# Rework of the kernel tail: last half of the second layer norm, interleaved with the deferred mLSTM state product of one head

A Trainium2 kernel in Tile, reviewed for correctness before it was run.

## The reference

~~~python
import jax, jax.numpy as jnp
from jax import lax
import numpy as np
D_MODEL = 1024
BATCH = 1
SEQ = 512
DEPTH = 1
DEC_BATCH = 8
DEC_SEQ = 1
PAST_LEN = 4096
PAGE_SIZE = 128
N_META = 16
CHUNK = 128
ML_HEADS = 4
ML_DK = D_MODEL // ML_HEADS
ML_DV = D_MODEL // ML_HEADS
RT_HEADS = 4
RT_DK = D_MODEL // RT_HEADS
RT_DV = D_MODEL // RT_HEADS
ML_W = ML_HEADS * ML_DV
RT_W = RT_HEADS * RT_DV
D_FF = ((-(-8 * D_MODEL // 3) + 255) // 256) * 256
ROPE_BASE = 10000.0
ALPHA = (2 * DEPTH) ** 0.25
BETA = (8 * DEPTH) ** -0.25
LN_EPS = 1e-5
SPLIT_SIZES = (ML_HEADS * ML_DK, ML_HEADS * ML_DK, ML_W, ML_W, ML_HEADS, ML_HEADS,
               RT_HEADS * RT_DK, RT_HEADS * RT_DK, RT_W, RT_W, D_MODEL, D_MODEL)
D_IN = sum(SPLIT_SIZES)
kernel_name = "mlstm_retention_gated_hybrid_step"
def _starts():
    return [int(s) for s in np.cumsum((0,) + SPLIT_SIZES)]
def layer_norm(x, g, b):
    xf = x.astype(jnp.float32)
    mu = jnp.mean(xf, axis=-1, keepdims=True)
    var = jnp.mean(jnp.square(xf - mu), axis=-1, keepdims=True)
    return ((xf - mu) * lax.rsqrt(var + LN_EPS) * g.astype(jnp.float32) + b.astype(jnp.float32)).astype(x.dtype)
def to_heads(t, n_heads):
    b_, l_, _ = t.shape
    return t.reshape(b_, l_, n_heads, -1).transpose(0, 2, 1, 3)
def head_norm_merge(h, g):
    n_heads, d = h.shape[1], h.shape[3]
    mu = jnp.mean(h, axis=-1, keepdims=True)
    var = jnp.mean(jnp.square(h - mu), axis=-1, keepdims=True)
    h = (h - mu) * lax.rsqrt(var + LN_EPS) * g.astype(jnp.float32).reshape(n_heads, 1, d)
    b_, _, l_, _ = h.shape
    return h.transpose(0, 2, 1, 3).reshape(b_, l_, n_heads * d)
def rotary(t, pos):
    d = t.shape[-1]
    inv = ROPE_BASE ** (-jnp.arange(0, d, 2, dtype=jnp.float32) / d)
    ang = pos[:, None] * inv[None, :]
    cos, sin = jnp.cos(ang), jnp.sin(ang)
    t1, t2 = t[..., : d // 2], t[..., d // 2:]
    return jnp.concatenate([t1 * cos - t2 * sin, t1 * sin + t2 * cos], axis=-1)
def mlstm_step(carry, xs):
    C, n, m = carry
    q, k, v, logi, logf = xs
    L = q.shape[2]
    b = jnp.cumsum(logf, axis=-1)
    causal = jnp.tril(jnp.ones((L, L), dtype=bool))
    dmat = jnp.where(causal, b[..., :, None] - b[..., None, :] + logi[..., None, :], -jnp.inf)
    inter = b + m[..., None]
    m_t = jnp.maximum(inter, jnp.max(dmat, axis=-1))
    w_intra = jnp.exp(dmat - m_t[..., None])
    w_inter = jnp.exp(inter - m_t)
    s = jnp.einsum('bhtd,bhsd->bhts', q, k) * w_intra
    num = (w_inter[..., None] * jnp.einsum('bhtd,bhde->bhte', q, C)
           + jnp.einsum('bhts,bhse->bhte', s, v))
    den = w_inter * jnp.einsum('bhtd,bhd->bht', q, n) + jnp.sum(s, axis=-1)
    h = num / jnp.maximum(jnp.abs(den), jnp.exp(-m_t))[..., None]
    b_last = b[..., -1]
    g_s = b_last[..., None] - b + logi
    m_new = jnp.maximum(b_last + m, jnp.max(g_s, axis=-1))
    w_s = jnp.exp(g_s - m_new[..., None])
    w_c = jnp.exp(b_last + m - m_new)
    C_new = w_c[..., None, None] * C + jnp.einsum('bhs,bhsd,bhse->bhde', w_s, k, v)
    n_new = w_c[..., None] * n + jnp.einsum('bhs,bhsd->bhd', w_s, k)
    return (C_new, n_new, m_new), h
def retention_step(S, xs):
    q, k, v = xs
    L = q.shape[2]
    lg = jnp.log1p(-jnp.exp2(-5.0 - jnp.arange(RT_HEADS, dtype=jnp.float32)))
    t = jnp.arange(L, dtype=jnp.float32)
    causal = t[:, None] >= t[None, :]
    decay = jnp.where(causal[None], jnp.exp((t[:, None] - t[None, :])[None] * lg[:, None, None]), 0.0)
    scores = jnp.einsum('bhtd,bhsd->bhts', q, k) * decay[None]
    o = (jnp.einsum('bhts,bhse->bhte', scores, v)
         + jnp.exp((t + 1.0)[None, :] * lg[:, None])[None, :, :, None] * jnp.einsum('bhtd,bhde->bhte', q, S))
    w = jnp.exp((L - 1.0 - t)[None, :] * lg[:, None])
    S_new = jnp.exp(L * lg)[None, :, None, None] * S + jnp.einsum('hs,bhsd,bhse->bhde', w, k, v)
    return S_new, o
def run_prompt(step, carry, xs):
    lead = jax.tree_util.tree_map(lambda a: a[:, :, :N_META], xs)
    carry, h_lead = step(carry, lead)
    def to_chunks(a):
        b_, h_, l_ = a.shape[:3]
        a = a[:, :, N_META:].reshape(b_, h_, (l_ - N_META) // CHUNK, CHUNK, *a.shape[3:])
        return jnp.moveaxis(a, 2, 0)
    carry, h_rest = lax.scan(step, carry, jax.tree_util.tree_map(to_chunks, xs))
    h_rest = jnp.moveaxis(h_rest, 0, 2)
    h_rest = h_rest.reshape(h_rest.shape[0], h_rest.shape[1], -1, h_rest.shape[-1])
    return carry, jnp.concatenate([h_lead, h_rest], axis=2)
def run_single(step, carry, xs):
    return step(carry, xs)
def token_mix(x, pos, run, ml_state, rt_state, w_in, b_in, ml_norm_g, rt_norm_g, w_out):
    f32 = jnp.float32
    proj = x @ w_in + b_in
    st = _starts()
    (mq, mk, mv, mo, mi, mf, rq, rk, rv, rg, ga, gb) = jnp.split(proj, st[1:-1], axis=-1)
    q = to_heads(mq, ML_HEADS).astype(f32)
    k = to_heads(mk, ML_HEADS).astype(f32) * (ML_DK ** -0.5)
    v = to_heads(mv, ML_HEADS).astype(f32)
    logi = mi.astype(f32).transpose(0, 2, 1)
    logf = jax.nn.log_sigmoid(mf.astype(f32)).transpose(0, 2, 1)
    ml_state, h_a = run(mlstm_step, ml_state, (q, k, v, logi, logf))
    h_a = head_norm_merge(h_a, ml_norm_g) * jax.nn.sigmoid(mo.astype(f32))
    rq_h = rotary(to_heads(rq, RT_HEADS).astype(f32), pos)
    rk_h = rotary(to_heads(rk, RT_HEADS).astype(f32), pos) * (RT_DK ** -0.5)
    rv_h = to_heads(rv, RT_HEADS).astype(f32)
    rt_state, h_b = run(retention_step, rt_state, (rq_h, rk_h, rv_h))
    h_b = head_norm_merge(h_b, rt_norm_g) * jax.nn.silu(rg.astype(f32))
    merged = jax.nn.sigmoid(ga.astype(f32)) * h_a + jax.nn.sigmoid(gb.astype(f32)) * h_b
    return merged.astype(x.dtype) @ w_out, ml_state, rt_state
def swiglu(x, w_gate, w_up, w_down):
    return (jax.nn.silu(x @ w_gate) * (x @ w_up)) @ w_down
def trunk(x, pos, run, ml_states, rt_states, w_in, b_in, ml_norm_g, rt_norm_g, w_out,
          ln1_g, ln1_b, w_gate, w_up, w_down, ln2_g, ln2_b):
    out_ml, out_rt = [], []
    for l in range(DEPTH):
        mix, ml_s, rt_s = token_mix(x, pos, run, ml_states[l], rt_states[l], w_in[l], b_in[l],
                                    ml_norm_g[l], rt_norm_g[l], w_out[l])
        x = layer_norm(ALPHA * x + mix, ln1_g[l], ln1_b[l])
        x = layer_norm(ALPHA * x + swiglu(x, w_gate[l], w_up[l], w_down[l]), ln2_g[l], ln2_b[l])
        out_ml.append(ml_s)
        out_rt.append(rt_s)
    C = jnp.stack([s[0] for s in out_ml])
    n = jnp.stack([s[1] for s in out_ml])
    m = jnp.stack([s[2] for s in out_ml])
    S = jnp.stack(out_rt)
    return x, C, n, m, S
def setup_inputs(seed: int = 0) -> dict:
    key = jax.random.key(seed)
    ks = jax.random.split(key, 24)
    f32 = jnp.float32
    st = _starts()
    col_scale = jnp.ones((D_IN,), f32)
    col_scale = col_scale.at[st[2]:st[3]].set(BETA).at[st[8]:st[9]].set(BETA)
    w_in = jax.random.normal(ks[0], (DEPTH, D_MODEL, D_IN), f32) * (D_MODEL ** -0.5) * col_scale
    b_in = jax.random.normal(ks[1], (DEPTH, D_IN), f32) * 0.02
    f_bias = jnp.linspace(3.0, 6.0, ML_HEADS, dtype=f32) + 0.1 * jax.random.normal(ks[2], (DEPTH, ML_HEADS), f32)
    b_in = b_in.at[:, st[5]:st[6]].set(f_bias)
    return {
        "x_prompt": jax.random.normal(ks[3], (BATCH, SEQ, D_MODEL), f32),
        "x_sample": jax.random.normal(ks[4], (DEC_BATCH, DEC_SEQ, D_MODEL), f32),
        "state_mlstm_C": jax.random.normal(ks[5], (DEPTH, DEC_BATCH, ML_HEADS, ML_DK, ML_DV), f32) * 0.1,
        "state_mlstm_n": jax.random.normal(ks[6], (DEPTH, DEC_BATCH, ML_HEADS, ML_DK), f32) * 0.1,
        "state_mlstm_m": jax.random.normal(ks[7], (DEPTH, DEC_BATCH, ML_HEADS), f32),
        "state_ret_S": jax.random.normal(ks[8], (DEPTH, DEC_BATCH, RT_HEADS, RT_DK, RT_DV), f32) * 0.1,
        "meta_tokens": jax.random.normal(ks[9], (N_META, D_MODEL), f32),
        "w_in": w_in,
        "b_in": b_in,
        "ml_norm_g": 1.0 + 0.02 * jax.random.normal(ks[10], (DEPTH, ML_W), f32),
        "rt_norm_g": 1.0 + 0.02 * jax.random.normal(ks[11], (DEPTH, RT_W), f32),
        "w_out": jax.random.normal(ks[12], (DEPTH, D_MODEL, D_MODEL), f32) * (D_MODEL ** -0.5) * BETA,
        "ln1_g": 1.0 + 0.02 * jax.random.normal(ks[13], (DEPTH, D_MODEL), f32),
        "ln1_b": 0.02 * jax.random.normal(ks[14], (DEPTH, D_MODEL), f32),
        "w_gate": jax.random.normal(ks[15], (DEPTH, D_MODEL, D_FF), f32) * (D_MODEL ** -0.5) * BETA,
        "w_up": jax.random.normal(ks[16], (DEPTH, D_MODEL, D_FF), f32) * (D_MODEL ** -0.5) * BETA,
        "w_down": jax.random.normal(ks[17], (DEPTH, D_FF, D_MODEL), f32) * (D_FF ** -0.5) * BETA,
        "ln2_g": 1.0 + 0.02 * jax.random.normal(ks[18], (DEPTH, D_MODEL), f32),
        "ln2_b": 0.02 * jax.random.normal(ks[19], (DEPTH, D_MODEL), f32),
    }
def reference(x_prompt, x_sample, state_mlstm_C, state_mlstm_n, state_mlstm_m, state_ret_S,
              meta_tokens, w_in, b_in, ml_norm_g, rt_norm_g, w_out,
              ln1_g, ln1_b, w_gate, w_up, w_down, ln2_g, ln2_b):
    f32 = jnp.float32
    meta = jnp.broadcast_to(meta_tokens.astype(x_prompt.dtype)[None], (BATCH, N_META, D_MODEL))
    xp = jnp.concatenate([meta, x_prompt], axis=1)
    pos_p = jnp.arange(N_META + SEQ, dtype=f32)
    ml0 = [(jnp.zeros((BATCH, ML_HEADS, ML_DK, ML_DV), f32), jnp.zeros((BATCH, ML_HEADS, ML_DK), f32),
            jnp.zeros((BATCH, ML_HEADS), f32)) for _ in range(DEPTH)]
    rt0 = [jnp.zeros((BATCH, RT_HEADS, RT_DK, RT_DV), f32) for _ in range(DEPTH)]
    yp, p_C, p_n, p_m, p_S = trunk(xp, pos_p, run_prompt, ml0, rt0, w_in, b_in, ml_norm_g, rt_norm_g, w_out,
                                   ln1_g, ln1_b, w_gate, w_up, w_down, ln2_g, ln2_b)
    y_prompt = yp[:, N_META:]
    pos_s = PAST_LEN + jnp.arange(DEC_SEQ, dtype=f32)
    mls = [(state_mlstm_C[l].astype(f32), state_mlstm_n[l].astype(f32), state_mlstm_m[l].astype(f32))
           for l in range(DEPTH)]
    rts = [state_ret_S[l].astype(f32) for l in range(DEPTH)]
    y_sample, s_C, s_n, s_m, s_S = trunk(x_sample, pos_s, run_single, mls, rts, w_in, b_in, ml_norm_g, rt_norm_g,
                                         w_out, ln1_g, ln1_b, w_gate, w_up, w_down, ln2_g, ln2_b)
    return (y_prompt, y_sample, p_C, p_n, p_m, p_S, s_C, s_n, s_m, s_S)
_first_inputs = setup_inputs
def setup_inputs(seed=0):
    import zlib
    import numpy as np
    out = dict(_first_inputs(seed))
    spreads = {}
    factors = {'ml_norm_g': 8.0,
     'rt_norm_g': 8.0,
     'ln1_g': 2.73,
     'ln1_b': 2.852,
     'ln2_g': 2.829,
     'ln2_b': 2.842}
    for name, (base, spread) in spreads.items():
        noise = np.random.default_rng([zlib.crc32(name.encode()), seed]).standard_normal(out[name].shape)
        drawn = base * np.exp(spread * noise) if base else spread * noise
        out[name] = __import__('jax').numpy.asarray(drawn.astype(out[name].dtype))
    for name, factor in factors.items():
        out[name] = (out[name] * factor).astype(out[name].dtype)
    return out
_narrow_inputs = setup_inputs
def setup_inputs(seed=0):
    out = dict(_narrow_inputs(seed))
    wider = {'ml_norm_g': 5.39, 'rt_norm_g': 4.79, 'ln2_g': 3.23, 'ln2_b': 3.18}
    for name, times in wider.items():
        mean = out[name].mean()
        out[name] = (mean + times * (out[name] - mean)).astype(out[name].dtype)
    return out
_drawn_inputs = setup_inputs
def setup_inputs(seed=0):
    import zlib
    import numpy as np
    out = dict(_drawn_inputs(seed))
    spreads = {}
    factors = {}
    for name, (base, spread) in spreads.items():
        noise = np.random.default_rng([zlib.crc32(name.encode()), seed]).standard_normal(out[name].shape)
        drawn = base * np.exp(spread * noise) if base else spread * noise
        out[name] = __import__('jax').numpy.asarray(drawn.astype(out[name].dtype))
    for name, factor in factors.items():
        out[name] = (out[name] * factor).astype(out[name].dtype)
    return out
~~~

## The kernel before

This version passed the check below.

Parts that the change does not touch are left out, as marked.

~~~python
from collections import defaultdict
from contextlib import ExitStack
import numpy as np
import concourse.bass as bass
import concourse.tile as tile
from concourse import mybir
F32 = mybir.dt.float32
F32R = mybir.dt.float32r
I32 = mybir.dt.int32
AF = mybir.ActivationFunctionType
ALU = mybir.AluOpType
AX = mybir.AxisListType
PSUM = bass.MemoryType.PSUM
DRAM = bass.MemoryType.DRAM
D = 1024
NM = 16
T = 528
NB = 8
NT = T + NB
NQ = NT - NM
H = 4
FF = 22
ALPHA = 2 ** 0.25
EPS = 1e-5
STILE = []
# ... lines 26 to 31 left out
SW = _off
MID = 256
MIDC = (slice(256, 512), slice(656, 912))
DT = MID + NM
SEC = {"mq": 0, "mk": 1, "mv": 2, "mo": 3, "rq": 4, "rk": 5, "rv": 6, "rg": 7, "ga": 8, "gb": 9}
STREAM = [("mv", 0), ("mv", 1), ("mk", 0), ("mk", 1), ("mq", 0), ("mq", 1),
          ("rv", 0), ("rv", 1), ("rk", 0), ("rk", 1), ("rq", 0), ("rq", 1),
          ("mo", 0), ("ga", 0), ("mo", 1), ("ga", 1), ("rg", 0), ("rg", 1), ("gb", 0), ("gb", 1)]
NS = len(STREAM)
WIDE = ("mk", "mv", "rk", "rv")
C_BIN = 0
C_GML = C_BIN + H * NS
C_GRT = C_GML + 8
C_LN = C_GRT + 8
C_RW = C_LN + 32
C_BG = C_RW + 20
C_RS = C_BG + 1
C_N = C_RS + 8
WARM = 7
# ... lines 51 to 59 left out
def body(nc, tc, a, o):
    ctx = ExitStack()
    V = nc.vector
    G = nc.gpsimd
    A = nc.scalar
    PE = nc.tensor
    SP = nc.sync
    const = ctx.enter_context(tc.tile_pool(name="const", bufs=1))
    wp = ctx.enter_context(tc.tile_pool(name="w", bufs=3))
    dram = ctx.enter_context(tc.tile_pool(name="dram", bufs=1, space=DRAM))
    pmain = ctx.enter_context(tc.tile_pool(name="pmain", bufs=2, space=PSUM))
    paux = ctx.enter_context(tc.tile_pool(name="paux", bufs=2, space=PSUM))
# ... lines 72 to 76 left out
    def stt(out, x, s, y, op0, op1, **kw):
        V.scalar_tensor_tensor(out, x, s, y, op0=op0, op1=op1, **kw)
    def ts(out, x, s1, op0, s2=None, op1=None):
        if op1 is None:
            V.tensor_scalar(out, x, s1, None, op0=op0)
# ... lines 82 to 102 left out
    def aux():
        return paux.tile([128, 512], F32, name="aux")
    def acc():
        return paux.tile([128, 512], F32, name="acc")
    cols = const.tile([128, C_N], F32, name="cols")
    ident = const.tile([128, 128], F32, name="ident")
    ones = const.tile([128, 128], F32, name="ones")
    onesR = const.tile([128, 2], F32R, name="onesR")
    nhalf = const.tile([128, 8], F32, name="nhalf")
    G.memset(nhalf, -0.5)
    onesD = const.tile([128, 128], F32, name="onesD")
# ... lines 114 to 117 left out
    NU = a["wall"].shape[0]
    state = {"loaded": 0, "split": 0}
    def load_units(upto):
        while state["loaded"] < min(upto, NU):
            u = state["loaded"]
            raw[u] = wp.tile([128, 1024], F32, name="raw")
            SP.dma_start(raw[u], a["wall"][u])
            state["loaded"] += 1
    def split_units(upto):
        while state["split"] < min(upto, NU):
# ... lines 128 to 130 left out
            else:
                h = wp.tile([128, 1024], F32R, name="wH")
                l = wp.tile([128, 1024], F32R, name="wL")
            start(split_g(h, l, raw.pop(u)))
            wH[u], wL[u] = h, l
            state["split"] += 1
    def mm3(out, lh, ll, rh, rl, start, stop):
        PE.matmul(out, ll, rh, start=start, stop=False)
        PE.matmul(out, lh, rl, start=False, stop=False)
# ... lines 140 to 149 left out
    def run_step(st, side=None):
        if st.first:
            tick()
            flush()
            drv["ps"] = pmain.tile([128, 2, 512], F32, name="pp")
# ... lines 155 to 174 left out
    def run_pair(ks, rhs, lo, n, evac, side=None):
        tick()
        flush()
        ps = pmain.tile([128, 2, 512], F32, name="pp")
# ... lines 179 to 191 left out
    def root(pool, v, shape):
        r = pool.tile(shape, F32, name="nr")
# ... lines 194 to 196 left out
    mgd = dram.tile([128, 2, 4, NQ], F32, name="mgd")
    right = tc.alloc_tile_pool(name="mg", bufs=1, side="right")
    mgH = right.tile([128, 4, NQ], F32R, name="mgH")
    mgL = right.tile([128, 4, NQ], F32R, name="mgL")
    keep = tc.alloc_tile_pool(name="keep", bufs=1, side="right")
    sm = tc.alloc_tile_pool(name="sm", bufs=2, side="right")
    pa = ExitStack()
    wk = pa.enter_context(tc.tile_pool(name="wk", bufs=1))
    xp = pa.enter_context(tc.tile_pool(name="x", bufs=1))
    rows_p = tc.alloc_tile_pool(name="rows", bufs=1, side="right")
    xH = xp.tile([128, 8, NT], F32R, name="xH")
    xL = xp.tile([128, 8, NT], F32R, name="xL")
    def wt(name, shape, bufs, dt=F32):
        return (keep if name in ("tmp", "sg") else wk).tile(shape, dt, name=name, bufs=bufs)
    cs = wk.tile([128, 2, NT], F32, name="cs")
    gc = wk.tile([128, 3, 5, H], F32, name="gc")
    dsc = keep.tile([128, 3, H, NB], F32, name="dsc")
    nst = keep.tile([128, H, 2, NB], F32, name="nst")
    pnout = keep.tile([128, H, 2], F32, name="pnout")
    kH = wk.tile([128, 2, T], F32R, name="kH")
    kL = wk.tile([128, 2, T], F32R, name="kL")
    qH = wk.tile([128, 2, 512], F32R, name="qH")
    qL = wk.tile([128, 2, 512], F32R, name="qL")
    vH = wk.tile([128, 4, 258], F32R, name="vH")
    vL = wk.tile([128, 4, 258], F32R, name="vL")
    sH = wk.tile([128, SW], F32R, name="sH")
    sL = wk.tile([128, SW], F32R, name="sL")
    sw = wk.tile([128, SW], F32, name="sw")
    natr = keep.tile([128, 4, 256], F32, name="natr")
    ST = ((0, 16), (32, 48), (64, 80))
    vst = wk.tile([80, 4, 258], F32R, name="vst")
    kst = wk.tile([80, 256], F32R, name="kst")
    tri = wk.tile([80, 4, 128], F32R, name="tri")
# ... lines 230 to 238 left out
    wg = rows_p.tile([128, 8, 8], F32, name="wg")
    wgs = rows_p.tile([128, 8, 72], F32R, name="wgs")
    G.memset(wgs.bitcast(F32), 0.0)
    min_ = rows_p.tile([4, NB], F32, name="min")
    xs = [wt("raw2", [128, 2, NT], 4) for _ in range(4)]
    for u in range(2):
        raw[u] = wp.tile([128, 1024], F32, name="raw")
        wH[u] = wp.tile([128, 1024], F32R, name="wH")
        wL[u] = wp.tile([128, 1024], F32R, name="wL")
    state["loaded"] = state["split"] = 2
    warm = const.tile([128, 4], F32, name="warm")
# ... lines 250 to 268 left out
    first_ps = [pmain.tile([128, 2, 512], F32, name="pp") for _ in range(2)]
    gps = [aux(), aux()]
    GT = [(j, min(128, NT - 128 * j)) for j in range(5)]
# ... lines 272 to 296 left out
    gd = dram.tile([H, T], F32, name="gd")
    dd = dram.tile([1, 3 * H * NB], F32, name="dd")
    gs = {}
    def gate_in():
        li = rows_p.tile([8, NT], F32, name="li")
# ... lines 302 to 313 left out
        f = rows_p.tile([128, 5, 4], F32, name="gf")
# ... lines 315 to 318 left out
    def gate_logs():
        f = gs["f"]
        u, z, z2, p = (rows_p.tile([128, 5, 4], F32, name=n) for n in ("gu", "gz", "gz2", "gp"))
# ... lines 322 to 333 left out
    def gate_tr():
        f = gs["f"]
        lf = rows_p.tile([4, NT], F32, name="lf")
# ... lines 337 to 346 left out
    def gate_rows():
        li, f = gs["li"][0:4], gs["lf"]
        B, av, g, m, on, ws = (rows_p.tile([4, T], F32, name=n) for n in ("B", "av", "g", "m", "on", "ws"))
# ... lines 350 to 356 left out
        ngt = rows_p.tile([4, 1], F32, name="ngt")
# ... lines 358 to 361 left out
    def gate_rows2():
# ... lines 363 to 365 left out
        G.dma_start(o["pm"], m[:, T - 1:T])
        act(en, m, AF.Exp, scale=-1.0)
        ts(en, en, 1e18, ALU.min)
        tt(en, en, en, ALU.mult)
        ts(en, en, EPS, ALU.mult)
        yield
        yield
        dr = rows_p.tile([4, 3, NB], F32, name="dr")
        mm = rows_p.tile([4, NB], F32, name="mm")
        mn = rows_p.tile([4, NB], F32, name="mn")
        tt(mm, f[:, T:], min_, ALU.add)
        tt(mn, mm, li[:, T:], ALU.max)
        G.dma_start(o["dm"], mn)
        tt(dr[:, 0], mm, mn, ALU.subtract)
        tt(dr[:, 1], li[:, T:], mn, ALU.subtract)
        ts(dr[:, 2], mn, -1.0, ALU.mult)
        act(dr, dr, AF.Exp)
        yield
        ts(dr[:, 1], dr[:, 1], 1.0 / 16, ALU.mult)
        ts(dr[:, 2], dr[:, 2], 1e18, ALU.min)
        tt(dr[:, 2], dr[:, 2], dr[:, 2], ALU.mult)
        ts(dr[:, 2], dr[:, 2], EPS, ALU.mult)
        G.dma_start(dd.rearrange("o (s h b) -> (o h) s b", s=3, h=H), dr)
        G.dma_start(dsc.rearrange("p s h b -> p (s h b)"), dd.to_broadcast([128, 3 * H * NB]))
    def gate_cols(which):
        ps = aux()
        for s in which:
            src = gs[("av", "ws", "en")[s]]
            for j in range(4 if s == 2 else 5):
                lo, n = (NM + 128 * j, 128) if s == 2 else (128 * j, STILE[j][0])
                c = (s * 5 + j) * 4
                PE.transpose(ps[:n, c:c + 4], src[:, lo:lo + n], ident[:4, :4])
        pv = ps[:, 0:60].rearrange("p (s j h) -> p s j h", s=3, j=5)
        for s in which:
# ... lines 400 to 404 left out
    def lt(name, shape, bufs, dt=F32):
        if "p" not in late:
            rows_p.release()
            late["p"] = tc.alloc_tile_pool(name="late", bufs=1, side="right")
        return late["p"].tile(shape, dt, name=name, bufs=bufs)
    def nat(br):
        if br == "r":
            return natr
        if "nat" not in late:
            late["nat"] = lt("natm", [128, 4, 256], 1)
        return late["nat"]
# ... lines 416 to 421 left out
    def ev_raw(h, b, sec, dt):
        br = sec[0]
        wide = sec in WIDE
        def go(ps):
# ... lines 426 to 432 left out
            act(r[:, dt, lo:].rearrange("p (a b) -> p a b", a=2), ps[:, :, :w], AF.Identity, bias=bcol(h, b))
            if dt == 1 and sec not in ("rk", "rq"):
                dcols(h, sec, r)
            if sec == "mk":
# ... lines 437 to 440 left out
    def dcols(h, sec, r):
        d = tiles[h]
        br = sec[0]
        if sec[1] == "v":
            d["dc" + br] = sm.tile([128, 3, 2, NB], F32, name="dc")
        V.tensor_copy(d["dc" + br][:, "qkv".index(sec[1])], r[:, :, T:])
    def rotary(h, sec, part):
# ... lines 448 to 454 left out
        if part < 4:
            i = part - 2
            w = wt("tmp", [128, NT], 3)
            tt(w[:, lo:], r[:, 1, lo:], (s, c)[i], ALU.mult)
            tt(x[:, i, lo:], x[:, i, lo:], w[:, lo:], (ALU.subtract, ALU.add)[i])
            return
        i = part - 4
# ... lines 462 to 467 left out
    def ev_gate(h, b, sec, dt):
        def go(ps):
# ... lines 470 to 478 left out
            elif sec == "rg":
                t = wt("sg", [128, NQ], 4)
                stt(t.rearrange("p (a b) -> p a b", a=2), ps[:, :, :260], bcol(h, b),
                    sg.rearrange("p (a b) -> p a b", a=2), ALU.add, ALU.mult)
                d["sB", dt] = t
            else:
                tt(d["sB", dt], d["sB", dt], sg, ALU.mult)
        return go
    def transposed(src, js):
        ps = aux()
        for i, j in enumerate(js):
            m = STILE[j][0]
            for dt in range(2):
                PE.transpose(ps[:m, i * 256 + dt * 128:i * 256 + dt * 128 + 128],
                             src[:, dt, 128 * j:128 * j + m], ident)
        return ps
    def v_tr(h, br, js):
# ... lines 496 to 499 left out
        if js == (4,):
            act(vst[0:16, 3, 0:256], ps[:16, :256])
            yield
            tt(vst[64:80, 3, 0:256], ps[:16, :256], vst[0:16, 3, 0:256].bitcast(F32), ALU.subtract)
            G.dma_start(vst[32:48, :, 0:256], vst[0:16, :, 0:256])
            return
        c = slice(js[0], js[0] + n)
        act(vH[:m, c, 0:256], x)
        yield
        tt(vL[:m, c, 0:256], x, vH[:m, c, 0:256].bitcast(F32), ALU.subtract)
        lo = max(js[0], 1)
        for (p, q), src in ((ST[0], vH), (ST[2], vL)):
            G.dma_start(vst[p:q, lo - 1:c.stop - 1, 0:256], src[0:16, lo:c.stop, 0:256])
    def k_tr(h, br, js):
# ... lines 514 to 521 left out
        if js == (4,):
            for p, q in (ST[0], ST[2]):
                act(kst[p:q], ps[:16, :256], AF.Copy, scale=w(4))
            yield
            stt(kst[32:48], ps[:16, :256], w(4), kst[0:16].bitcast(F32), ALU.mult, ALU.subtract)
            return
        kwH = wt("kwH", [128, 2, 256], 2, F32R)
        kwL = wt("kwL", [128, 2, 256], 2, F32R)
        d["kwt", js[0]] = (kwH, kwL)
        for i, j in enumerate(js):
            d["kw", j] = (kwH[:, i], kwL[:, i])
            act(kwH[:m, i], ps[:m, i * 256:(i + 1) * 256], AF.Copy, scale=w(j))
        yield
        for i, j in enumerate(js):
            stt(kwL[:m, i], ps[:m, i * 256:(i + 1) * 256], w(j), kwH[:m, i].bitcast(F32), ALU.mult, ALU.subtract)
    def kv_mm(h, br, js):
        d = tiles[h]
        mid = br == "r" and js[0] == 2
        if js[0] == 0 or mid:
            d["acc"] = [acc(), acc()]
        for j in js:
            for dt in range(2):
                c = slice(dt * 128, (dt + 1) * 128)
                out = d["acc"][dt][:, :258]
                if j == 4:
                    PE.matmul(out, kst[:, c], vst[:, 3, :], start=False, stop=True)
                else:
                    kwH, kwL = d["kw", j]
                    mm3(out, kwH[:, c], kwL[:, c], vH[:, j, :], vL[:, j, :], j == 0 or mid and j == 2, br == "r" and j == 1)
    def kv_mid(h):
        for dt in range(2):
            act(sH[:, MIDC[dt]], tiles[h]["acc"][dt][:, :256])
        yield
        for dt in range(2):
            c = MIDC[dt]
            tt(sL[:, c], tiles[h]["acc"][dt][:, :256], sH[:, c].bitcast(F32), ALU.subtract)
    LATE = 1
    kvd = dram.tile([128, 4, 4, 258], F32, name="kvd")
    kve = dram.tile([80, 2, 258], F32, name="kve")
    def kv_save(h, br, js):
        if js == (4,):
            G.dma_start(kve[:, 0, :256], kst.bitcast(F32))
            G.dma_start(kve[:, 1], vst[:, 3, :].bitcast(F32))
            return
        c = slice(js[0], js[0] + 2)
        for i in range(2):
            G.dma_start(kvd[:, i, c, :256], tiles[h]["kwt", js[0]][i].bitcast(F32))
        for i, x in ((2, vH), (3, vL)):
            G.dma_start(kvd[:, i, c], x[:, c].bitcast(F32))
    def kv_load(pool):
        m = pool.tile([128, 4, 4, 258], F32R, name="kvm")
        e = pool.tile([80, 2, 258], F32R, name="kve")
        for i in range(4):
            n = 256 if i < 2 else 258
            SP.dma_start(m[:, i, :, :n].bitcast(F32), kvd[:, i, :, :n])
        SP.dma_start(e[:, 0, :256].bitcast(F32), kve[:, 0, :256])
        SP.dma_start(e[:, 1].bitcast(F32), kve[:, 1])
        return m, e
    def kv_late(m, e, ps, dt):
        c = slice(dt * 128, (dt + 1) * 128)
        for j in range(4):
            mm3(ps[:, dt, :258], m[:, 0, j, c], m[:, 1, j, c], m[:, 2, j, :], m[:, 3, j, :], j == 0, False)
        PE.matmul(ps[:, dt, :258], e[:, 0, c], e[:, 1, :], start=False, stop=True)
    def kv_out(h, br):
        d = tiles[h]
        out = o["pC"] if br == "m" else o["pS"]
        for dt in range(2):
            t = wt("tmp", [128, NT], 3)[:, :256]
            ps = d["acc"][dt]
            if br == "r":
                tt(t, ps[:, 0:256], sH[:, MIDC[dt]].bitcast(F32), ALU.add)
                tt(t, t, sL[:, MIDC[dt]].bitcast(F32), ALU.add, G)
            else:
                act(t, ps[:, 0:256])
                act(pnout[:, h, dt:dt + 1], ps[:, 256:257])
            G.dma_start(out[h, dt * 128:(dt + 1) * 128, :], t)
    def gload(h):
        d = tiles[h]
        d["G"] = wt("GD", [128, 2 * DT], 1)[:, :512]
        SP.dma_start(d["G"], gd[h:h + 1, NM:].to_broadcast([128, 512]))
    def dload(h):
        d = tiles[h]
        d["D"] = wt("GD", [128, 2 * DT], 1)
        SP.dma_start(d["D"], a["dtab"][h])
    def w_make(h, j):
        m, oc, off = STILE[j]
        n = 512 - oc
        act(sw[:m, off:off + n], tiles[h]["G"][:m, oc:], AF.Exp, bias=gc[:m, 0, j, h:h + 1], scale=-1.0)
        w = sw[:m, off:off + (112 if j == 0 else m)]
        G.affine_select(out=w, in_=w, pattern=[[1, 112 if j == 0 else m]], compare_op=ALU.is_ge, fill=0.0,
                        base=NM if j == 0 else 0, channel_multiplier=-1)
    def scores(h, br, j):
# ... lines 614 to 616 left out
        for dt in range(2):
            c = slice(128 * j, 128 * j + m)
            mm3(ps[:m, :n], kH[:, dt, c], kL[:, dt, c], qH[:, dt, oc:oc + n], qL[:, dt, oc:oc + n], dt == 0, dt == 1)
        x = sw[:m, off:off + n]
        if br == "m":
# ... lines 622 to 637 left out
        if j:
            tt(tri[32:48, j - 1, 112:], x[0:16, 0:16], tri[0:16, j - 1, 112:].bitcast(F32), ALU.subtract)
        if j < 4:
            tt(sL[:, off:off + n], x, sH[:, off:off + n].bitcast(F32), ALU.subtract)
    def pv(h, br, i):
        d = tiles[h]
        if i == 0:
            d["sum"] = sm.tile([128, 4], F32, name="sum")
            d["den"] = sm.tile([128, 4], F32, name="den")
        ps = acc()
        n = 258 if br == "m" else 256
        mid = br == "r" and i > 1
        if mid:
            for dt in range(2):
                c = slice(128 * i, 128 * i + 128)
                mm3(ps[:, :n], qH[:, dt, c], qL[:, dt, c], sH[:, MIDC[dt]], sL[:, MIDC[dt]], dt == 0, False)
        for j in range(2 if mid else 0, i + 1):
            m, oc, off = STILE[j]
            c = slice(off + 128 * i - oc, off + 128 * i - oc + 128)
            mm3(ps[:, :n], sH[:, c], sL[:, c], vH[:, j, :n], vL[:, j, :n], j == 0, False)
        PE.matmul(ps[:, :n], tri[:, i, :], vst[:, i, :n], start=False, stop=True)
        c = C_RS + 2 * h + i - 2
        act(nat(br)[:, i, :], ps[:, :256], accum_out=d["sum"][:, i:i + 1],
            **({"scale": cols[:, c:c + 1]} if mid else {}))
        if br == "m":
            V.tensor_copy(d["den"][:, i:i + 1], ps[:, 256:257])
    def head_norm(h, br):
        d = tiles[h]
        x = nat(br)
        mean, sq, e = d["sum"], sm.tile([128, 4], F32, name="sq"), d["den"]
# ... lines 668 to 672 left out
        for i in range(4):
            w = wt("tmp", [128, NT], 3)[:, :256]
            act(w, x[:, i, :], AF.Square, bias=mean[:, i:i + 1], accum_out=sq[:, i:i + 1])
        if br == "m":
            tt(e, e, gc[:, 2, 0:4, h], ALU.max)
        yield
        if br == "m":
            stt(sq, sq, 1.0 / 256, e, ALU.mult, ALU.add)
        else:
            ts(sq, sq, 1.0 / 256, ALU.mult, EPS, ALU.add)
        r = root(sm, sq, [128, 4])
        tt(mean, mean, r, ALU.mult, G)
        yield
        yield
        for i in range(4):
            ts(x[:, i, :], x[:, i, :], r[:, i:i + 1], ALU.mult, mean[:, i:i + 1], ALU.add)
        d["nat" + br] = x
    def back(h, br, et):
        ps = aux()
        for i in range(4):
            PE.transpose(ps[:, 128 * i:128 * (i + 1)], tiles[h]["nat" + br][:, i, et * 128:(et + 1) * 128], ident)
        return ps
    def gcol(h, br, et):
        c = (C_GML if br == "m" else C_GRT) + 2 * h + et
        return cols[:, c:c + 1]
    def dec_rows(h, br):
        d = tiles[h]
        dc = d["dc" + br]
        ps = aux()
        PE.transpose(ps[:32, :128], dc[:, 0:2].rearrange("p s t b -> p (s t b)"), ident)
        t = wt("tmp", [128, NT], 3)[:32, :128]
        act(t, ps[:32, :128])
        kq = dram.tile([32, 128], F32, name="kq%d%s" % (h, br))
        d["kq" + br] = kq
        G.dma_start(kq, t)
        vs = sm.tile([128, 2, NB], F32, name="vs")
# ... lines 709 to 713 left out
        d["y" + br] = sm.tile([128, 2, NB], F32, name="y")
    def dec_load(h, br, b):
        d = tiles[h]
        c = lt("dC", [128, 512], 3)
        SP.dma_start(c, a["sC" if br == "m" else "sS"][h, :, b, :])
        k = lt("dkq", [128, 512], 3)
        row = d["kq" + br].rearrange("(s b) c -> b s c", b=NB)[b:b + 1]
        SP.dma_start(k.rearrange("p (s c) -> p s c", s=4), row.broadcast_to([128, 4, 128]))
        d["dC" + br, b] = (c, k)
    def dec_unit(h, br, b):
# ... lines 724 to 726 left out
        for et in range(2):
            act(t[:, et, :], k[:, 256:512], AF.Copy, scale=d["vs" + br][:, et, b:b + 1])
        yield
        w = dsc[:, 0, h, b:b + 1] if br == "m" else float(GAMMA[h])
# ... lines 731 to 735 left out
    def dec_stat1(h, br):
        d = tiles[h]
        y = d["y" + br]
        pk = sm.tile([128, 2, NB], F32, name="pk")
        tt(pk[:, 0], y[:, 0], y[:, 1], ALU.add)
        if br == "m":
            dc = d["dcm"]
            n1 = sm.tile([128, 2, NB], F32, name="n1")
# ... lines 744 to 751 left out
    def dec_stat2(h, br):
# ... lines 753 to 755 left out
        ps = aux()
        PE.matmul(ps[:, :w], ones, pk.rearrange("p a b -> p (a b)")[:, :w], start=True, stop=True)
        yc = sm.tile([128, 2, NB], F32, name="yc")
        for et in range(2):
            stt(yc[:, et], ps[:, 0:NB], -1.0 / 256, y[:, et], ALU.mult, ALU.add)
        d["yc" + br] = yc
        y2 = sm.tile([128, 2, NB], F32, name="y2")
# ... lines 763 to 765 left out
        if br == "m":
            dn = sm.tile([128, NB], F32, name="dn")
            act(dn, ps[:, NB:2 * NB])
            da = sm.tile([128, NB], F32, name="da")
# ... lines 770 to 775 left out
    def dec_stat3(h, br):
        d = tiles[h]
        ps = aux()
        PE.matmul(ps[:, :NB], ones, d["y2" + br][:, 0], start=True, stop=True)
        v8 = sm.tile([128, NB], F32, name="v8")
        if br == "m":
            stt(v8, ps[:, :NB], 1.0 / 256, d["da"], ALU.mult, ALU.add)
        else:
            ts(v8, ps[:, :NB], 1.0 / 256, ALU.mult, EPS, ALU.add)
        r = root(sm, v8, [128, NB])
        yield
        hd = sm.tile([128, 2, NB], F32, name="hd")
# ... lines 788 to 796 left out
    def gated_b(h, dt, t):
        d = tiles[h]
        ps = back(h, "r", dt)
        sg = d["sB", dt]
        stt(t[:, :512], ps, gcol(h, "r", dt), sg[:, :512], ALU.mult, ALU.mult)
        if h < H - 1:
# ... lines 803 to 841 left out
    JP = ((0, 1), (2, 3), (4,))
    VT = {"m": (9, 11, 13), "r": (37, 39, 41)}
    KT = {"m": (18, 20, 22), "r": (46, 48, 50)}
    DEC = {"m": (33, 35, 37, 42, 47, 52, 56, 59), "r": (64, 67, 70, 73, 76, 79, 82, 85),
           "last": (58, 60, 62, 64, 66, 68, 70, 72)}
    KVS = (21, 23, 25)
    KV = {"m": (21, 23, 25), "r": (50, 54, 56)}
    SC = {"m": 28, "r": 56}
    DROW = {"m": 27, "r": 54}
    ROT = {"rk": (37, 38, 41, 42, 43, 44), "rq": (45, 46, 49, 50, 51, 52)}
    for h in range(H):
        for br in "mr":
            P = lambda f, *x, h=h, br=br: (lambda: f(h, br, *x))
# ... lines 855 to 912 left out
    def mg_load(c):
        if "mg" not in late:
            late["p"].release()
            late["mg"] = tc.alloc_tile_pool(name="mg0", bufs=1, side="right")
            late["mgx"] = late["mg"].tile([128, 2, 4, NQ], F32R, name="mg0")
# ... lines 918 to 951 left out
    zp = pb.enter_context(tc.tile_pool(name="z", bufs=1))
    bt = pb.enter_context(tc.tile_pool(name="bt", bufs=1))
    z = zp.tile([128, 8, NQ], F32, name="z")
    x1_pool = tc.alloc_tile_pool(name="x1", bufs=1)
    x1H = x1_pool.tile([128, 8, NQ], F32R, name="x1H")
    x1L = x1_pool.tile([128, 8, NQ], F32R, name="x1L")
    wz = tc.alloc_tile_pool(name="wz", bufs=1)
    wx = tc.alloc_tile_pool(name="wx", bufs=1)
    U2 = unit
    UF = unit + 8
    for i in (U2 + 3, UF + 3):
        extra[i] = lambda: (wz.tile([128, 1024], F32R, name="wzH"), wz.tile([128, 1024], F32R, name="wzL"))
    for i in range(4, 8):
        extra[U2 + i] = lambda: (wx.tile([128, 1024], F32R, name="wxH", bufs=4),
                                 wx.tile([128, 1024], F32R, name="wxL", bufs=4))
    Ssum = zp.tile([128, NQ], F32, name="Ssum")
# ... lines 968 to 972 left out
    def centre(mean, js, s, sq):
        for j in js:
            tt(z[:, j, s], z[:, j, s], mean, ALU.subtract)
            sq[j] = bt.tile([128, 260], F32, name="sq", bufs=8)
            act(sq[j], z[:, j, s], AF.Square)
    def fold(sq, js, eng=None):
        for j in js[1:]:
            tt(sq[js[0]], sq[js[0]], sq[j], ALU.add, eng)
    def token_cols(src, pc, start=True, stop=True):
        for i in range(5):
            PE.matmul(pc[:52, i:i + 1], src[:, i * 52:(i + 1) * 52], ones[:, 0:1], start=start, stop=stop)
    def over_tokens(r):
        pr = aux()
        for i in range(5):
            PE.transpose(pr[:, i * 52:(i + 1) * 52], r[:, i:i + 1].to_broadcast([52, 128]), ident[:52, :52])
        return pr
    def layer_norm(lo, finish):
        n = 260
        s = slice(lo, lo + n)
        ps = aux()
        PE.matmul(ps[:, :n], onesD, Ssum[:, s], start=True, stop=True)
        mean = ps[:, :n]
        yield
        sq = {}
        centre(mean, range(0, 4), s, sq)
        fold(sq, (0, 1, 2, 3), G)
        yield
        centre(mean, range(4, 8), s, sq)
        yield
        fold(sq, (4, 5, 6, 7, 0))
        yield
        pc = aux()
        token_cols(sq[4], pc)
        vc = bt.tile([52, 5], F32, name="vc", bufs=1)
        ts(vc, pc[:52, 0:5], 1.0 / D, ALU.mult, EPS, ALU.add)
        r = root(bt, vc, [52, 5])
        yield
        yield from finish(over_tokens(r)[:, :n], s)
    def gain(which, j):
        c = C_LN + which * 16 + j
        return cols[:, c:c + 1], cols[:, c + 8:c + 9]
    def ln1_finish(pr, s):
        for j in range(10):
            if j < 8:
                g, b = gain(0, j)
                stt(z[:, j, s], z[:, j, s], g, pr, ALU.mult, ALU.mult)
                act(z[:, j, s], z[:, j, s], AF.Identity, bias=b)
                act(x1H[:, j, s], z[:, j, s])
            if j >= 2:
                i = j - 2
                tt(x1L[:, i, s], z[:, i, s], x1H[:, i, s].bitcast(F32), ALU.subtract, G if i % 2 else V)
            if j == 4:
                yield
    def ln2_finish(pr, s):
        for j in range(3):
            g, b = gain(1, j)
            stt(z[:, j, s], z[:, j, s], g, pr, ALU.mult, ALU.mult)
            act(z[:, j, s], z[:, j, s], AF.Identity, bias=b)
            SP.dma_start(o["yT"][:, j, s], z[:, j, s])
        rb = bt.tile([128, 260], F32, name="rb", bufs=1)
        act(rb, pr)
        yield
        for j in range(3, 8):
            tt(z[:, j, s], z[:, j, s], rb, ALU.mult, G)
        yield
        for j in range(3, 8):
            g, b = gain(1, j)
            act(z[:, j, s], z[:, j, s], AF.Identity, bias=b, scale=g)
            SP.dma_start(o["yT"][:, j, s], z[:, j, s])
    def steps(gen, when):
        cnt = [0]
# ... lines 1044 to 1059 left out
    def units_at(first, when):
        when = list(when)
        cnt = [0]
        def go(i):
            for n, t in enumerate(when):
                if t == cnt[0]:
                    split_units(first + n + 1)
# ... lines 1067 to 1074 left out
    def load_z(j):
        SP.dma_start(z[:, j, :], a["xT"][:, j, NM:])
    load_z(0)
    load_z(1)
# ... lines 1079 to 1081 left out
    for u in range(4):
        run_pair(out_ks(u), rhs_mg, 0, 260, ev2(u, 0), each(wside, side_at((H * NS + u) * 4)))
    assert not sched
    side = each(units_at(UF, (5, 7, 9, 11)), steps(layer_norm(0, ln1_finish), (2, 3, 5, 7, 9, 11, 13)))
    for u in range(4):
# ... lines 1087 to 1092 left out
    hp = tc.alloc_tile_pool(name="h", bufs=1, side="right")
    hH = hp.tile([128, FF, NQ], F32R, name="hH")
    hL = hp.tile([128, FF, NQ], F32R, name="hL")
    full = [(0, 260), (260, 260)]
    NP = 4
# ... lines 1098 to 1107 left out
    def ev_g(i):
        def go(ps):
            g = bt.tile([128, NQ], F32, name="gt", bufs=2)
# ... lines 1111 to 1122 left out
    def ev_gu(i, lo):
        def go(ps):
            g = bt.tile([128, NQ], F32, name="gt", bufs=2)[:, :260]
# ... lines 1126 to 1140 left out
    for i in range(NP, FF):
        run_step(Step(unit, kcols, rhs_x1, full, True, True, ev_g(i)))
        run_step(Step(unit + 1, kcols, rhs_x1, full, True, True, ev_u(i)))
        unit += 2
    wz.release()
# ... lines 1146 to 1152 left out
    wy = tc.alloc_tile_pool(name="wy", bufs=3)
    UL = NU - 6
    for i in range(3):
        extra[UL + i] = lambda: (wy.tile([128, 1024], F32R, name="wyH"), wy.tile([128, 1024], F32R, name="wyL"))
    kvp = tc.alloc_tile_pool(name="kvp", bufs=1)
    kvx = kv_load(kvp)
    for j in range(6):
        k0 = 0
# ... lines 1161 to 1165 left out
    ks = [(k, tuple((UL + 2 * (k // 8) + i, slice(k % 8 * 128, k % 8 * 128 + 128)) for i in range(2))) for k in range(FF)]
    sA, sB = slice(0, 260), slice(260, NQ)
    def ev_pair(ps):
        stt(z[:, 6:8, sA], z[:, 6:8, sA], ALPHA, ps[:, :, :260], ALU.mult, ALU.add)
# ... lines 1170 to 1175 left out
    def ev_six(ps):
        stt(z[:, 6, sB], z[:, 6, sB], ALPHA, ps[:, 0, :260], ALU.mult, ALU.add)
        add_sum(6, sB)
    tail = {}
    ones7 = bt.tile([128, 128], F32, name="ones7")
    V.memset(ones7, 1.0 / 896)
    def seven():
        ps = aux()
        PE.matmul(ps[:, :260], ones7, Ssum[:, sB], start=True, stop=True)
        mean = ps[:, :260]
        yield
        sq = {}
        stt(z[:, 7, sB], z[:, 7, sB], ALPHA, mean, ALU.mult, ALU.subtract)
        centre(mean, range(0, 4), sB, sq)
        fold(sq, (0, 1, 2, 3), G)
        yield
        centre(mean, range(4, 7), sB, sq)
        yield
        fold(sq, (4, 5, 6, 0))
        tail["sq"] = sq
    lnA = layer_norm(0, ln2_finish)
    side = each(steps(lnA, (3, 4, 5, 7, 12, 15, 17)), steps(seven(), (13, 14, 15, 18)))
    run_pair([(k, ws[:1]) for k, ws in ks], rhs_h, 260, 260, ev_six, side)
    last_ps = {}
    run_pair([(k, ws[1:]) for k, ws in ks], rhs_h, 260, 260, lambda ps: last_ps.update(ps=ps), side)
    tick()
    flush()
    z7 = z[:, 7, sB]
    tt(z7, z7, last_ps["ps"][:, 0, :260], ALU.add)
    sq = tail["sq"]
    sq7 = bt.tile([128, 260], F32, name="sq", bufs=8)
    act(sq7, z7, AF.Square)
    pc = aux()
    token_cols(z7, pc)
    pd = aux()
    PE.matmul(pd[:, :260], onesD, z7, start=True, stop=True)
    tt(sq[4], sq[4], sq7, ALU.add)
    dc = bt.tile([52, 5], F32, name="dc", bufs=1)
    act(dc, pc[:52, 0:5], AF.Square, scale=1.0 / D)
    ts(dc, dc, -EPS, ALU.add)
    pv2 = acc()
    token_cols(sq[4], pv2)
    vc = bt.tile([52, 5], F32, name="vc", bufs=1)
    stt(vc, pv2[:52, 0:5], 1.0 / D, dc, ALU.mult, ALU.subtract)
    r = root(bt, vc, [52, 5])
    late_ps = pmain.tile([128, 2, 512], F32, name="pp")
    kv_late(*kvx, late_ps, 0)
    pr = over_tokens(r)
    kv_late(*kvx, late_ps, 1)
    for j in (6, 7, 0, 1, 2, 3, 4, 5):
        tt(z[:, j, sB], z[:, j, sB], pd[:, :260], ALU.subtract)
    for _ in lnA:
        pass
    t = bt.tile([128, NQ], F32, name="gt", bufs=2)[:, :512].rearrange("p (a b) -> p a b", a=2)
    tn = bt.tile([128, 2], F32, name="tn", bufs=1)
    def late_out(dt):
        act(t[:, dt], late_ps[:, dt, :256])
        act(tn[:, dt:dt + 1], late_ps[:, dt, 256:257])
        SP.dma_start(o["pC"][LATE][dt * 128:(dt + 1) * 128, :], t[:, dt])
    late_out(0)
    rb = bt.tile([128, 260], F32, name="rb", bufs=1)
    act(rb, pr[:, :260])
    for j in (6, 7):
        tt(z[:, j, sB], z[:, j, sB], rb, ALU.mult, G)
    def scale(j):
        tt(z[:, j, sB], z[:, j, sB], pr[:, :260], ALU.mult)
    def affine(j, vec):
        g, b = gain(1, j)
        if vec:
            ts(z[:, j, sB], z[:, j, sB], g, ALU.mult, b, ALU.add)
        else:
            act(z[:, j, sB], z[:, j, sB], AF.Identity, bias=b, scale=g)
    def put(j):
        SP.dma_start(o["yT"][:, j:j + 2, sB], z[:, j:j + 2, sB])
    for j in (0, 1, 2, 3, 4, 5):
        scale(j)
        if j in (0, 2, 4):
            affine(j, False)
        if j in (1, 3, 5):
            affine(j, True)
            put(j - 1)
    affine(6, False)
    affine(7, True)
    put(6)
    late_out(1)
    SP.dma_start(o["pn"][:, LATE], tn)
    kvp.release()
    wy.release()
    hp.release()
    pb.close()
    ctx.close()
def _gammas():
    lg = np.log1p(-np.exp2(-5.0 - np.arange(H, dtype=np.float32))).astype(np.float32)
    return lg
GAMMA = np.exp(_gammas()).astype(np.float32)
def _constants():
    lg = _gammas()
    inv = (10000.0 ** (-np.arange(0, 256, 2, dtype=np.float64) / 256)).astype(np.float32)
    pos = np.concatenate([np.arange(T), np.full(NB, 4096)]).astype(np.float32)
    ang = (pos[None, :] * inv[:, None]).astype(np.float32)
    cs = np.stack([np.cos(ang), np.sin(ang)], axis=1).astype(np.float32)
    u = np.arange(T, dtype=np.float32)[None, :] - np.arange(128, dtype=np.float32)[:, None]
    ch = np.where(u >= 0, np.exp((T - 1.0 - MID - np.arange(128))[None, :, None] * lg[:, None, None]), 0)
    dt = np.where(u >= 0, np.exp(np.maximum(u, 0)[None] * lg[:, None, None]), 0).astype(np.float32) / np.float32(16)
    w = np.exp(((T - 1.0) - np.arange(T))[None, :] * lg[:, None]).astype(np.float32) / np.float32(16)
    rw = np.zeros((128, H, 5), np.float32)
    for j in range(5):
        n = min(128, T - 128 * j)
        rw[:n, :, j] = w[:, 128 * j:128 * j + n].T
    dt = np.concatenate([dt[:, :, :DT], ch[:, :, :DT].astype(np.float32) / np.float32(16)], axis=2).astype(np.float32)
# ... lines 1286 to 1288 left out
def _pack(inp):
# ... lines 1290 to 1305 left out
    for h in range(H):
        for b, (sec, dt) in enumerate(STREAM):
            c = colsof(h, sec, dt)
            units.append(unit(wi[:, c]))
# ... lines 1310 to 1345 left out
OUTS = {
    "yT": (128, 8, NQ),
    "pC": (H, 256, 256),
    "pS": (H, 256, 256),
    "pn": (128, H, 2),
    "pm": (H, 1),
    "dC": (H, 128, NB, 512),
# ... lines 1353 to 1356 left out
def kernel(**inputs):
    import concourse.bacc as _bacc
    from concourse.bass_utils import run_bass_kernel_spmd as _run
    arr = _pack(inputs)
    nc = _bacc.Bacc("TRN2", target_bir_lowering=False, num_devices=1)
    a = {n: nc.dram_tensor(n, v.shape, mybir.dt.from_np(v.dtype), kind="ExternalInput").ap() for n, v in arr.items()}
    o = {n: nc.dram_tensor(n, s, F32, kind="ExternalOutput").ap() for n, s in OUTS.items()}
    with tile.TileContext(nc) as tc:
        body(nc, tc, a, o)
    r = _run(nc, [arr], core_ids=[0]).results[0]
    y = r["yT"].transpose(2, 1, 0).reshape(NQ, D)
    def unst(s):
        return np.ascontiguousarray(
            s.reshape(H, 128, NB, 2, 256).transpose(2, 0, 4, 3, 1).reshape(1, NB, H, 256, 256))
    pn = r["pn"].transpose(1, 2, 0).reshape(1, 1, H, 256)
    dn = r["dn"].transpose(3, 1, 2, 0).reshape(1, NB, H, 256)
    return (np.ascontiguousarray(y[:512])[None], np.ascontiguousarray(y[512:])[:, None],
            r["pC"][None, None], np.ascontiguousarray(pn), r["pm"].reshape(1, 1, H), r["pS"][None, None],
            unst(r["dC"]), np.ascontiguousarray(dn), np.ascontiguousarray(r["dm"].T)[None], unst(r["dS"]))
~~~

## The change

The tail shortens the chain from the last feed-forward column block to the final stores. The two sums of squares now meet inside PSUM as a two-matmul group per token column, so the vector add that joined them goes away. The deferred state product for head `LATE` is cut into pieces, the first of which fills TensorE while the reciprocal root is computed, with its two halves in separate PSUM tiles. Scaling, affine, state copies and stores become one loop over the eight feature blocks, shared between VectorE and ScalarE.

~~~diff
--- before.py
+++ after.py
@@ -576,13 +576,15 @@
             SP.dma_start(m[:, i, :, :n].bitcast(F32), kvd[:, i, :, :n])
         SP.dma_start(e[:, 0, :256].bitcast(F32), kve[:, 0, :256])
         SP.dma_start(e[:, 1].bitcast(F32), kve[:, 1])
         return m, e
-    def kv_late(m, e, ps, dt):
+    def kv_late(m, e, ps, dt, js):
         c = slice(dt * 128, (dt + 1) * 128)
-        for j in range(4):
-            mm3(ps[:, dt, :258], m[:, 0, j, c], m[:, 1, j, c], m[:, 2, j, :], m[:, 3, j, :], j == 0, False)
-        PE.matmul(ps[:, dt, :258], e[:, 0, c], e[:, 1, :], start=False, stop=True)
+        for j in js:
+            if j < 4:
+                mm3(ps[:, :258], m[:, 0, j, c], m[:, 1, j, c], m[:, 2, j, :], m[:, 3, j, :], j == 0, False)
+            else:
+                PE.matmul(ps[:, :258], e[:, 0, c], e[:, 1, :], start=False, stop=True)
     def kv_out(h, br):
         d = tiles[h]
         out = o["pC"] if br == "m" else o["pS"]
         for dt in range(2):
@@ -1201,65 +1203,55 @@
     tick()
     flush()
     z7 = z[:, 7, sB]
     tt(z7, z7, last_ps["ps"][:, 0, :260], ALU.add)
-    sq = tail["sq"]
+    sq4 = tail["sq"][4]
     sq7 = bt.tile([128, 260], F32, name="sq", bufs=8)
     act(sq7, z7, AF.Square)
+    pv2 = acc()
     pc = aux()
     token_cols(z7, pc)
+    for i in range(5):
+        for n, x in enumerate((sq4, sq7)):
+            PE.matmul(pv2[:52, i:i + 1], x[:, i * 52:(i + 1) * 52], ones[:, 0:1], start=(n == 0), stop=(n == 1))
     pd = aux()
     PE.matmul(pd[:, :260], onesD, z7, start=True, stop=True)
-    tt(sq[4], sq[4], sq7, ALU.add)
     dc = bt.tile([52, 5], F32, name="dc", bufs=1)
     act(dc, pc[:52, 0:5], AF.Square, scale=1.0 / D)
     ts(dc, dc, -EPS, ALU.add)
-    pv2 = acc()
-    token_cols(sq[4], pv2)
     vc = bt.tile([52, 5], F32, name="vc", bufs=1)
     stt(vc, pv2[:52, 0:5], 1.0 / D, dc, ALU.mult, ALU.subtract)
     r = root(bt, vc, [52, 5])
-    late_ps = pmain.tile([128, 2, 512], F32, name="pp")
-    kv_late(*kvx, late_ps, 0)
+    lps = [acc(), pmain.tile([128, 2, 512], F32, name="pp")[:, 0]]
+    kv_late(*kvx, lps[0], 0, (0, 1))
+    for j in range(8):
+        tt(z[:, j, sB], z[:, j, sB], pd[:, :260], ALU.subtract)
     pr = over_tokens(r)
-    kv_late(*kvx, late_ps, 1)
-    for j in (6, 7, 0, 1, 2, 3, 4, 5):
-        tt(z[:, j, sB], z[:, j, sB], pd[:, :260], ALU.subtract)
+    kv_late(*kvx, lps[0], 0, (2, 3, 4))
+    kv_late(*kvx, lps[1], 1, range(5))
     for _ in lnA:
         pass
     t = bt.tile([128, NQ], F32, name="gt", bufs=2)[:, :512].rearrange("p (a b) -> p a b", a=2)
     tn = bt.tile([128, 2], F32, name="tn", bufs=1)
     def late_out(dt):
-        act(t[:, dt], late_ps[:, dt, :256])
-        act(tn[:, dt:dt + 1], late_ps[:, dt, 256:257])
+        act(t[:, dt], lps[dt][:, :256])
+        act(tn[:, dt:dt + 1], lps[dt][:, 256:257])
         SP.dma_start(o["pC"][LATE][dt * 128:(dt + 1) * 128, :], t[:, dt])
-    late_out(0)
-    rb = bt.tile([128, 260], F32, name="rb", bufs=1)
-    act(rb, pr[:, :260])
-    for j in (6, 7):
-        tt(z[:, j, sB], z[:, j, sB], rb, ALU.mult, G)
-    def scale(j):
+    for j in range(8):
+        g, b = gain(1, j)
         tt(z[:, j, sB], z[:, j, sB], pr[:, :260], ALU.mult)
-    def affine(j, vec):
-        g, b = gain(1, j)
-        if vec:
-            ts(z[:, j, sB], z[:, j, sB], g, ALU.mult, b, ALU.add)
-        else:
+        if j in (3, 5):
+            gp, bp = gain(1, j - 1)
+            ts(z[:, j - 1, sB], z[:, j - 1, sB], gp, ALU.mult, bp, ALU.add)
+        if j not in (2, 4):
             act(z[:, j, sB], z[:, j, sB], AF.Identity, bias=b, scale=g)
-    def put(j):
-        SP.dma_start(o["yT"][:, j:j + 2, sB], z[:, j:j + 2, sB])
-    for j in (0, 1, 2, 3, 4, 5):
-        scale(j)
-        if j in (0, 2, 4):
-            affine(j, False)
-        if j in (1, 3, 5):
-            affine(j, True)
-            put(j - 1)
-    affine(6, False)
-    affine(7, True)
-    put(6)
-    late_out(1)
-    SP.dma_start(o["pn"][:, LATE], tn)
+        if j == 1:
+            late_out(0)
+        if j == 4:
+            late_out(1)
+            SP.dma_start(o["pn"][:, LATE], tn)
+        if j % 2:
+            SP.dma_start(o["yT"][:, j - 1:j + 1, sB], z[:, j - 1:j + 1, sB])
     kvp.release()
     wy.release()
     hp.release()
     pb.close()
~~~

## The check

The check is the build for the chip, then a run in the instruction-level simulator with its race detector on. The run must end, and the outputs must be finite and agree with the reference within bounds. The ways it can end:

A. it passes
B. a data race: two accesses to the same memory (SBUF, PSUM or DRAM) that nothing orders, a PSUM bank conflict among them
C. a semaphore race: a wait that different increments can meet, or an increment or clear that is not ordered with a wait and can change what the wait sees
D. deadlock or hang: instructions wait on each other for ever, whether the build finds the cycle, the simulator stops, or the run times out
E. NaN or inf turns up in an output or on the way
F. wrong values: finite, but they differ from the reference by more than the check allows
G. a read of memory that was never written or still holds another tile's data, or an access out of bounds
H. the build refuses the kernel: no space, an operand or instruction that the hardware rules do not allow, or a check of the builder such as low-precision accumulation
I. the chip stops the program with an error

## The review, before the run

**PSUM capacity.** `pmain` holds two tiles of two banks. `paux` holds two slots each for `aux` and `acc`. That is 4 + 4 = 8 banks, and the change adds no tag.

**Slots, by tag.**
- `acc`: the tail takes `pv2`, then `lps[0]`. Earlier users in the shown code (`kv_mm`, `pv`) are read out in the first phase, so two tiles meet two slots.
- `aux`: the tail takes `pc`, `pd` and the `pr` of `over_tokens`. The third needs a freed slot. `pc` is last read by `act(dc, pc[:52, 0:5], ...)`, which `r` depends on, and `pr` needs `r` anyway. No cycle.
- `pp`: `lps[1]` needs one slot. The `ev_six` tile is free once that evacuation has run, and `last_ps` is free after the `tt` into `z7`.
- `sq`: 8 slots. `lnA` used 8 and has folded them, `seven` used 7, and `sq7` is one more. No tile lives longer than before.

**Accumulation in `pv2`.** For each column `i`, `sq4` goes with `start=True` and `sq7` follows at once with `stop=True`. The Trainium skill's page "PSUM — Partial Sum Buffer" says a first matmul clears the written bits of the whole bank on the quadrants it touches, but not the data. The start for column `i+1` therefore clears column `i`'s bits only after that column is complete. With the loops the other way round (all `sq4` columns first) this would have failed; as written it is sound.

**The split group in `lps[0]`.** `kv_late(..., (0, 1))` starts the group at `j == 0`. The `over_tokens` transposes come between, in an `aux` bank. `(2, 3, 4)` then continues with `start=False` and ends with the `stop=True` matmul of `e`. No other start touches that `acc` bank. `lps[1]` runs `range(5)` in one go. Every `j` from 0 to 4 appears once per half.

**Shapes.** `lps[0]` is a `[128, 512]` tile. `lps[1]` is `[:, 0]` of a `[128, 2, 512]` tile, also `[128, 512]`. Both are sliced `[:, :258]`, inside one bank. The unused second bank is never read. Slicing a view of an unnamed tile already occurs (`wt("GD", ...)[:, :512]`).

**Algebra.** The first seven blocks are centred on their own mean, so the remaining mean is `sum(z7)/D`, which is `pd`. The variance is `(sum sq4 + sum sq7)/D - (sum z7/D)^2 + EPS`. `dc` holds the square minus `EPS`, and `vc` subtracts it. `sq4` is already `4+5+6+0` after the `fold` in `seven`, with 1, 2 and 3 folded into 0. Nothing is lost by dropping the vector add.

**Order on `z7`.** The `Square`, `token_cols(z7, pc)` and the `pd` matmul all read `z7` before the loop that subtracts `pd`. Tracked dependencies keep it so.

**Final loop, per block.** All eight are multiplied by `pr`. The affine is on ScalarE for 0, 1, 3, 5, 6 and 7; blocks 2 and 4 get it on VectorE at `j` = 3 and 5 with `gain(1, j - 1)`. Stores at `j` = 1, 3, 5 and 7 cover all pairs, each after both affines. `late_out(0)` and `late_out(1)` fill both halves of `t` and `tn` before the `pn` store.

**Names.** `late_ps`, the tail's `rb`, `scale`, `affine` and `put` have no user left. The new body-level `g`, `b`, `x` and `n` shadow nothing that a pending closure reads; the rest of `lnA` uses its own locals.

**Engine rules.** `stt(vc, pv2, ..., dc)` and the `z` operations have one PSUM input each. GpSimd no longer multiplies in the tail and never touches PSUM.

**Least trust.** The two-matmul float32 groups in `pv2`, five to one bank, deserve the least trust. The loop nest closes that doubt.

Chances: A 94%, B 1%, C 0.5%, D 1%, E 0.5%, F 1.5%, G 0.5%, H 0.9%, I 0.1%.

Forecast: A.

## The result

The version passed the check. It also gave the right result on a Trainium2 chip.

## An earlier try

An earlier version of this change gave wrong values:

~~~text
output 0 (1, 512, 1024): relative error 1.601e-01 (under 2e-2 is asked for); farthest at (0, 467, 671): -3.6756629943847656 for -11.482860565185547
output 1 (8, 1, 1024): relative error 2.362e-01 (under 2e-2 is asked for); farthest at (6, 0, 723): -3.455542802810669 for -10.262472152709961
output 2 (1, 1, 4, 256, 256): relative error 2.103e-06 (under 2e-2 is asked for); farthest at (0, 0, 3, 134, 156): -0.01692621409893036 for -0.016927644610404968
output 3 (1, 1, 4, 256): relative error 2.043e-06 (under 2e-2 is asked for); farthest at (0, 0, 3, 172): -0.21925288438796997 for -0.21925175189971924
output 4 (1, 1, 4): relative error 4.103e-07 (under 2e-2 is asked for); farthest at (0, 0, 1): 1.98052978515625 for 1.9805281162261963
output 5 (1, 1, 4, 256, 256): relative error 4.757e-07 (under 2e-2 is asked for); farthest at (0, 0, 3, 25, 73): 0.4262455403804779 for 0.4262465536594391
output 6 (1, 8, 4, 256, 256): relative error 7.633e-07 (under 2e-2 is asked for); farthest at (0, 4, 1, 191, 171): 0.06265801191329956 for 0.06265629827976227
output 7 (1, 8, 4, 256): relative error 9.541e-07 (under 2e-2 is asked for); farthest at (0, 4, 1, 191): -0.049540139734745026 for -0.049541108310222626
[cut]
~~~

From that version to this one:

~~~diff
--- before.py
+++ after.py
@@ -1233,22 +1233,22 @@
     t = bt.tile([128, NQ], F32, name="gt", bufs=2)[:, :512].rearrange("p (a b) -> p a b", a=2)
     tn = bt.tile([128, 2], F32, name="tn", bufs=1)
     def late_out(dt):
         act(t[:, dt], lps[dt][:, :256])
         act(tn[:, dt:dt + 1], lps[dt][:, 256:257])
         SP.dma_start(o["pC"][LATE][dt * 128:(dt + 1) * 128, :], t[:, dt])
     for j in range(8):
         g, b = gain(1, j)
         tt(z[:, j, sB], z[:, j, sB], pr[:, :260], ALU.mult)
-        if j in (3, 6):
+        if j in (3, 5):
             gp, bp = gain(1, j - 1)
             ts(z[:, j - 1, sB], z[:, j - 1, sB], gp, ALU.mult, bp, ALU.add)
-        if j not in (2, 5):
+        if j not in (2, 4):
             act(z[:, j, sB], z[:, j, sB], AF.Identity, bias=b, scale=g)
         if j == 1:
             late_out(0)
         if j == 4:
             late_out(1)
             SP.dma_start(o["pn"][:, LATE], tn)
         if j % 2:
             SP.dma_start(o["yT"][:, j - 1:j + 1, sB], z[:, j - 1:j + 1, sB])
     kvp.release()
~~~

## Why

The closest place is the pairing of affine and store in the final loop, and the earlier try decides it.

**Affine before store.** The store `SP.dma_start(o["yT"][:, j - 1:j + 1, sB], z[:, j - 1:j + 1, sB])` runs at `j` = 1, 3, 5 and 7. ScalarE applies gain and bias in the same trip as the scaling, for every block except 2 and 4. VectorE applies them to block 2 at `j` = 3 and to block 4 at `j` = 5. Both calls stand above the stores of pairs (2, 3) and (4, 5), so each store reads finished blocks.

The earlier try had `if j in (3, 6):` and `if j not in (2, 5):`. Block 5 was then scaled at `j` = 5 and stored in that trip, and it received its gain and bias only at `j` = 6. Tile keeps conflicting accesses to the same bytes in the order of the code, so the late write had to wait for the store's read. The result was therefore a finite wrong value and not a race.

The tool text fits. Features 671 and 723 are 5·128 + 31 and 5·128 + 83, both in block 5. Token 467 lies in `sB` (260 to 519). Point (6, 0, 723) is token 518, also in `sB`. The wanted values are 3.12 and 2.97 times the stored ones, which suits a missing `ln2_g` gain drawn around 2.83 plus a small bias. The printed difference between the tries is these two conditions, and with them corrected the check passed.

**Two-matmul groups in `pv2`.** Column `i` gets `sq4` with `start=(n == 0)` and `sq7` immediately after. A start in the bank meets only completed columns, whose data it leaves alone. With the two loops exchanged, the starts of columns 1 to 4 would clear the bits of the columns before them. On a chip `sq7` would then overwrite `sq4` in columns 0 to 3 (not run).

**Split group in `lps[0]`.** `(0, 1)` opens it and `(2, 3, 4)` closes it. The transposes of `over_tokens` between them write an `aux` tile, which is another bank. The outputs of this product, 2 and 3, agreed to about 2e-6 already in the earlier try. On a chip, starting the second part with its own `start=True` would have lost chunks 0 and 1 (not run).

**`z7` before centring.** `act(sq7, z7, AF.Square)`, `token_cols(z7, pc)` and the `pd` matmul stand above the loop that subtracts `pd`, so they read the uncentred block. `vc` is then the sum of squares over `D`, minus the squared mean, plus `EPS`. Subtracting `pd` from block 7 before the first two had read it would make `vc` wrong (not run).

**Slots.** `pr` needs a third `aux` tile. The slot of `pc` is free after `act(dc, pc[:52, 0:5], ...)`, which stands above `r` and hence above `pr`.

**Not settled.** The report of the earlier try gives only one relative error and the farthest point per output and is cut after output 7, so it does not show the other blocks one by one. The margin of the passing run is not printed, and neither is any timing.

## On a chip

The version gave the right result on a Trainium2 chip, so correctness there rests on that run for its inputs and not on the simulator alone. The Trainium skill's "PSUM — Partial Sum Buffer" page says the chip raises no error when one group's first matmul clears another's bits, so in a run there only a comparison with a reference would have shown a slip in `pv2`. Whether the shorter chain saves time is shown by nothing here.

## The review in hindsight

The forecast was right. The step that decided it is "Stores at `j` = 1, 3, 5 and 7 cover all pairs, each after both affines", reached by listing which engine handles each block and in which trip. The earlier try broke exactly this property, for block 5.

The reading of the `pv2` nesting and of the split group in `lps[0]` also agrees with the passing run.

One flaw is of weight only. The review names `pv2` as the place of least trust and gives the store pairing one sentence, without working out a neighbouring choice of trips. Moving the second VectorE trip from 5 to 6 is enough to store a block without its gain and bias, so that loop stood nearer to a fault than the review suggests.

## What to carry to other kernels

When work on blocks is shared between engines, deferred by a trip, and stored in pairs inside the same loop, write out for each block the trip of its last update and the trip of its store. Under Tile an update placed after the store in the code is ordered behind it, so it can give finite wrong values with no race reported. When several accumulation groups share a PSUM bank, finish each group before the next one starts, because a first matmul clears the written bits of the whole bank on its quadrants. Use the farthest index of a failed comparison to name the block before looking for the cause.
